# A change to a kernel

A Trainium2 kernel in raw Bass. Each change is traced through the code before it is run; then its result is given, and at the end why.

## The inputs

From the reference program:

~~~python
D_MODEL = 1024
BATCH = 1
SEQ = 256
DEPTH = 1
D_RNN = D_MODEL
N_RNN_BLOCKS = 8
RNN_BLOCK = D_RNN // N_RNN_BLOCKS
RNN_CONV_W = 4
LRU_C = 8.0
D_CONF = D_MODEL
CONF_CONV_W = 31
N_GROUPS = 4
EXPERTS_PER_GROUP = 8
N_EXPERTS = N_GROUPS * EXPERTS_PER_GROUP
TOP_K_IN_GROUP = 2
D_EXPERT = 256
RMS_EPS = 1e-6
LN_EPS = 1e-5
SPLITS = (D_RNN, 2 * D_RNN, 2 * D_RNN + D_CONF, 2 * D_RNN + 2 * D_CONF,
          2 * D_RNN + 2 * D_CONF + D_MODEL)
D_IN_PROJ = 2 * D_RNN + 2 * D_CONF + 2 * D_MODEL
kernel_name = "hawk_conformer_hmoe_block"
_drawn_inputs = setup_inputs
def setup_inputs(seed: int = 0) -> dict:
    key = jax.random.key(seed)
    ks = jax.random.split(key, 24)
    f32 = jnp.float32
    L = DEPTH
    def nrm(k, shape, scale):
        return jax.random.normal(k, shape, f32) * scale
    a0 = jax.random.uniform(ks[6], (L, D_RNN), f32, 0.9, 0.999)
    return {
        "x": jax.random.normal(ks[0], (BATCH, SEQ, D_MODEL), f32),
        "g_mix": 1.0 + nrm(ks[1], (L, D_MODEL), 0.01),
        "w_in": nrm(ks[2], (L, D_MODEL, D_IN_PROJ), D_MODEL ** -0.5),
        "rnn_conv_w": nrm(ks[3], (L, RNN_CONV_W, D_RNN), RNN_CONV_W ** -0.5),
        "rnn_conv_b": nrm(ks[4], (L, D_RNN), 0.01),
        "lru_w_r": nrm(ks[5], (L, N_RNN_BLOCKS, RNN_BLOCK, RNN_BLOCK), RNN_BLOCK ** -0.5),
        "lru_b_r": nrm(ks[7], (L, N_RNN_BLOCKS, RNN_BLOCK), 0.01),
        "lru_w_i": nrm(ks[8], (L, N_RNN_BLOCKS, RNN_BLOCK, RNN_BLOCK), RNN_BLOCK ** -0.5),
        "lru_b_i": nrm(ks[9], (L, N_RNN_BLOCKS, RNN_BLOCK), 0.01),
        "lru_a_param": jnp.log(a0) - jnp.log1p(-a0),
        "w_rnn_out": nrm(ks[10], (L, D_RNN, D_MODEL), D_RNN ** -0.5),
        "conf_conv_w": nrm(ks[11], (L, CONF_CONV_W, D_CONF), CONF_CONV_W ** -0.5),
        "conf_conv_b": nrm(ks[12], (L, D_CONF), 0.01),
        "conf_ln_g": 1.0 + nrm(ks[13], (L, D_CONF), 0.01),
        "conf_ln_b": nrm(ks[14], (L, D_CONF), 0.01),
        "w_conf_out": nrm(ks[15], (L, D_CONF, D_MODEL), D_CONF ** -0.5),
        "w_out": nrm(ks[16], (L, D_MODEL, D_MODEL), D_MODEL ** -0.5),
        "g_ffn": 1.0 + nrm(ks[17], (L, D_MODEL), 0.01),
        "w_group_router": nrm(ks[18], (L, D_MODEL, N_GROUPS), D_MODEL ** -0.5),
        "b_group_router": nrm(ks[19], (L, N_GROUPS), 0.01),
        "w_expert_router": nrm(ks[20], (L, D_MODEL, N_EXPERTS), D_MODEL ** -0.5),
        "b_expert_router": nrm(ks[21], (L, N_EXPERTS), 0.01),
        "w_gate": nrm(ks[22], (L, N_EXPERTS, D_MODEL, D_EXPERT), D_MODEL ** -0.5),
        "w_up": nrm(ks[23], (L, N_EXPERTS, D_MODEL, D_EXPERT), D_MODEL ** -0.5),
        "w_down": nrm(jax.random.fold_in(key, 99), (L, N_EXPERTS, D_EXPERT, D_MODEL), D_EXPERT ** -0.5),
        "g_final": 1.0 + nrm(jax.random.fold_in(key, 100), (D_MODEL,), 0.01),
    }
def setup_inputs(seed=0):
    import zlib
    import numpy as np
    out = dict(_drawn_inputs(seed))
    spreads = {}
    factors = {'g_mix': 12.03,
     'rnn_conv_b': 8.801,
     'lru_b_r': 36.98,
     'lru_b_i': 29.551,
     'conf_ln_g': 200.0,
     'conf_ln_b': 200.0,
     'b_group_router': 21.568,
     'b_expert_router': 64.0,
     'g_final': 181.31,
     'conf_conv_b': 8.0,
     'g_ffn': 8.0}
    for name, (base, spread) in spreads.items():
        noise = np.random.default_rng([zlib.crc32(name.encode()), seed]).standard_normal(out[name].shape)
        drawn = base * np.exp(spread * noise) if base else spread * noise
        out[name] = __import__('jax').numpy.asarray(drawn.astype(out[name].dtype))
    for name, factor in factors.items():
        out[name] = (out[name] * factor).astype(out[name].dtype)
    return out
~~~

## The kernel

This version passes the check below. Parts that the changes do not touch are left out, as marked.

~~~python
from contextlib import ExitStack
import concourse.bass as bass
from concourse import mybir
F32 = mybir.dt.float32
F32R = mybir.dt.float32r
BF16 = mybir.dt.bfloat16
I32 = mybir.dt.int32
ALU = mybir.AluOpType
ACT = mybir.ActivationFunctionType
ENG = mybir.EngineType
AX = mybir.AxisListType.X
P = 128
T = 256
TC = T // P
D = 1024
KC = D // P
CONVW = 31
RNNW = 4
# ... lines 19 to 24 left out
FE = 256
# ... lines 26 to 29 left out
PANEL = 2048
PN = PANEL // KC
SEG = D // PN
NMIX = 9 * SEG
UNITS = 6
RING = 8
SPAN = 4
SPAN_UNITS = SPAN * UNITS
# ... lines 38 to 45 stand in the diff
    shape = list(ap.shape)
    shape[axis] = n
    return ap.broadcast_to(shape)
def build(nc, x, g_mix, w_in, rnn_conv_w, rnn_conv_b, lru_w_r, lru_b_r, lru_w_i, lru_b_i, lru_a_param,
# ... lines 50 to 52 left out
    stack = ExitStack()
    mixer_mem = ExitStack()
    def sb(name, shape, dt=F32, where=None):
        return (where or stack).enter_context(nc.sbuf_tensor(name, shape, dt))
    def loop(engine, lo, hi):
        return nc.Fori(lo, hi, engines=(engine,), hint_back_edge=True)
# ... lines 59 to 64 stand in the diff
        with ExitStack() as alias:
            hres = sb("hres", [P, TC, D], F32, alias)
            actT = sb("actT", [P, KC, T], F32, alias)
        extra = sb("extra", [P, 2, PANEL])
        par = sb("par", [P, KC, NROW])
        ident = sb("ident", [P, P])
        ones = sb("ones", [P, P])
# ... lines 72 to 84 left out
        u_hi = sb("u_hi", [P, KC, T], F32R, mixer_mem)
        u_lo = sb("u_lo", [P, KC, T], F32R, mixer_mem)
        MIXER = [("bufG", 0), ("cpad", CONVW - 1), ("bufC", 0), ("bufA", RNNW - 1), ("gateA", 0),
                 ("bufB", 0), ("bufD", 0), ("gateB", 0)]
        with ExitStack() as alias:
            bufG, cpad, bufC, bufA, gateA, bufB, bufD, gateB = (
                sb(name, [P, KC, T + pad], F32, alias) for name, pad in MIXER)
# ... lines 92 to 102 stand in the diff
        ring_high = sb("ring_high", [P, 2 * (RING - LOW), PANEL], F32, moe_mem)
        with ExitStack() as alias:
            hg = sb("hg", [P, TC, D], F32, alias)
        xslot = sb("xslot", [P, KC, QUAD * SLOTS], F32, moe_mem)
        hn_hi = sb("hn_hi", [P, TC, D], F32R, moe_mem)
# ... lines 108 to 117 left out
        rt = sb("rt", [P, 12, TC, NE], F32, moe_mem)
        mask = sb("mask", [P, TC, NE], BF16, moe_mem)
        comb_hl = sb("comb_hl", [P, TC, NE, 2], F32R, moe_mem)
# ... lines 121 to 127 stand in the diff
        router_in = sem("router_in")
        gains_in = sem("gains_in")
        mixw_full = [sem(f"mixw_full{i}") for i in range(SEG)]
        ex_full = [sem(f"ex_full{i}") for i in range(RING)]
        extra_full = sem("extra_full")
        pe_h_in = sem("pe_h_in")
        out_done = sem("out_done")
        gp_step = sem("gp_step")
# ... lines 136 to 141 stand in the diff
        act_uT = sem("act_uT")
        dve_uT = sem("dve_uT")
        pe_par = sem("pe_par")
        par_ready = sem("par_ready")
        act_ssq = sem("act_ssq")
        dve_var = sem("dve_var")
# ... lines 148 to 153 stand in the diff
        act_tap = sem("act_tap")
        act_ctap = sem("act_ctap")
        dve_labs = sem("dve_labs")
        dve_lsc = sem("dve_lsc")
        pe_chunk = sem("pe_chunk")
        act_evac = sem("act_evac")
        dve_conv4 = sem("dve_conv4")
        pe_lru = sem("pe_lru")
        act_lru = sem("act_lru")
# ... lines 163 to 168 stand in the diff
        dve_norm = sem("dve_norm")
        act_silu = sem("act_silu")
        dve_yb = sem("dve_yb")
# ... lines 172 to 215 left out
        def rows_by_chunk(w):
            return w.rearrange("(k p) n -> p k n", p=P)
        win_v = rows_by_chunk(w_in[0])
# ... lines 219 to 224 stand in the diff
            return ring[:, 2 * u:2 * u + 2, :] if u < LOW else ring_high[:, 2 * (u - LOW):2 * (u - LOW) + 2, :]
        def slot_kn(t, s):
            return t[:, s, :].rearrange("p (k n) -> p k n", k=KC)
        param_rows = [(R_GMIX, g_mix), (R_CCW, conf_conv_w[0]), (R_RCW, rnn_conv_w[0]), (R_RCB, rnn_conv_b),
                      (R_CCB, conf_conv_b), (R_GFFN, g_ffn),
# ... lines 230 to 254 stand in the diff
                before = n - (SPAN_UNITS if n == EXTRA else RING)
                g, pair, part = first + before // UNITS, before % UNITS // 3, before % 3
                if part < 2:
                    sp.wait_ge((pe_gu_half, pe_gu)[part], g * 2 + (pair + 1))
                else:
                    sp.wait_ge(pe_down, g * 2 + (pair + 2))
            order = [(seg, p) for p in range(SEG) for seg in (SEG_CVAL, SEG_CGATE)]
            order += [(seg, p) for seg in (SEG_RNN, SEG_GELU, SEG_GA, SEG_GB, 6, 7, 8) for p in range(SEG)]
            for k in range(NMIX):
                if k >= SEG:
                    sp.wait_ge(pe_chunk, KC + 2 * (k - SEG + 1))
                seg, p = order[k]
                if seg < 6:
                    src = win_v[:, :, seg * D + p * PN: seg * D + (p + 1) * PN]
# ... lines 269 to 281 stand in the diff
            sp.dma_start(gfin[:, :], bcast(g_final.rearrange("(a d) -> a d", a=1), 0, P)).then_inc(gains_in, 16)
            load_unit((LOW + 1) // UNITS, LOW + 1)
            for p in (1, 3):
                sp.wait_ge(pe_wout, 2 * (p + 1))
                for s in (HI_SLOT + p, MIX_SLOT + p):
                    load_unit(0, s // 2)
            sp.wait_ge(pe_h_in, 1)
            load_unit(EXTRA // UNITS, EXTRA)
            sp.wait_ge(dve_rankT, 1)
            for q in range(NQ):
                sp.dma_start(rank_q[:, q, :], rankT[q * QUAD:(q + 1) * QUAD, :]).then_inc(rankq_in, 16)
# ... lines 293 to 296 left out
            sp.wait_ge(rounds_ready, 1)
# ... lines 298 to 302 left out
            for tc in range(TC):
                for half in range(2):
                    cols = slice(half * D // 2, (half + 1) * D // 2)
                    sp.wait_ge(dve_out, 2 * tc + half + 1)
                    sp.dma_start(out_v[:, tc, cols], hres[:, tc, cols]).then_inc(out_done, 16)
            sp.wait_ge(out_done, 16 * 2 * TC)
        @block.gpsimd
        def _(gp):
            n = [0]
            def link(ins):
                n[0] += 1
                ins.then_inc(gp_step, 1)
                gp.wait_ge(gp_step, n[0])
# ... lines 316 to 334 left out
            gp.memset(wslot[:, :], 0.0).then_inc(dve_ws, 1)
            gp.wait_ge(dve_ws, 1)
# ... lines 337 to 341 left out
            gp.wait_ge(mixw_full[SEG - 1], 16)
            gp.dma_start(lruw[:, 0, :, :], lru_w_r[0].rearrange("h i j -> i h j")).then_inc(lruw_in, 16)
            gp.dma_start(lruw[:, 1, :, :], lru_w_i[0].rearrange("h i j -> i h j")).then_inc(lruw_in, 16)
            gp.dma_start(wrt[:, :, 0:NG], rows_by_chunk(w_group_router[0])).then_inc(router_in, 16)
# ... lines 346 to 356 stand in the diff
            ready(ACT.Sqrt, 0)
            for tc in range(TC):
                act.wait_ge(x_in[tc], 16)
                act.activation(gateA[:, 4 * tc:4 * tc + 4, :].rearrange("p a b -> p (a b)"), hres[:, tc, :], ACT.Square,
# ... lines 361 to 363 left out
            for b in range(2):
                act.wait_ge(pe_uT, b + 1)
                act.activation(uT_pair(actT, b), ps[:, 4 + b, :], ACT.Copy).then_inc(act_uT, 1)
            for b in range(4):
                if b < 2:
                    act.wait_ge(pe_uT, b + 1)
# ... lines 370 to 382 stand in the diff
                               ).then_inc(act_whi, 1)
            def take_panel(k, func, dst, before=None):
                for m in (2 * k, 2 * k + 1):
                    c = m % KC
                    act.wait_ge(pe_chunk, KC + m + 1)
                    if before:
                        before(c)
                    act.activation(dst[:, c, 0:T], ps[:, m % 4, 0:T], func).then_inc(act_evac, 1)
            def take_ga(p):
                take_panel(K_GA + p, ACT.Sigmoid, gateA, before=lambda c: act.wait_ge(dve_cmul, c + 1))
            def take_gb(p):
                take_panel(K_GB + p, ACT.Sigmoid, gateB)
            def take_ya(p):
                take_panel(K_YA + p, ACT.Copy, bufD)
            for k in SPLIT[:3]:
                weight_hi(k)
            act.wait_ge(dve_labs, 1)
            act.activation(lsc[:, 1, :], lsc[:, 0, :], ACT.Exp, scale=-1.0).then_inc(act_lexp, 1)
# ... lines 401 to 440 stand in the diff
            for c in range(KC):
# ... lines 442 to 461 stand in the diff
            weight_hi(K_GA + 8)
            weight_hi(K_GA + 9)
            act.wait_ge(dve_lru, 4)
            act.activation(bufA_r[:, :, 0:T], bufG[:, :, :], ACT.Copy).then_inc(act_split, 1)
            take_gb(2)
            act.wait_ge(dve_cent, 1)
            act.activation(bufB[:, :, :], cpad[:, :, CONVW - 1:], ACT.Square).then_inc(act_sq, 1)
# ... lines 469 to 474 left out
            for c in range(KC):
                act.activation(bufC[:, c, :], cpad[:, c, CONVW - 1:], ACT.Silu, scale=par[:, c, R_LNG:R_LNG + 1],
                               bias=par[:, c, R_LNB:R_LNB + 1]).then_inc(act_silu, 1)
            act.wait_ge(act_silu, KC)
            for half in C_HALVES:
                act.activation(cpad_r[:, half, 0:T], bufC[:, half, :], ACT.Copy).then_inc(act_split, 1)
# ... lines 481 to 486 left out
            for p in range(SEG):
                weight_hi(K_YB + 2 + p)
                for c in (2 * p, 2 * p + 1):
                    act.wait_ge(dve_yb, 2 * c + 2)
                    act.activation(bufA_r[:, c, 0:T], gateA[:, c, :], ACT.Copy).then_inc(act_split, 1)
# ... lines 492 to 498 left out
            def take_hT(p):
                for c in (2 * p, 2 * p + 1):
                    act.wait_ge(pe_hT, c + 1)
                    act.activation(actT[:, c, :], ps[:, c % 2, 0:T], ACT.Copy).then_inc(act_hT, 1)
# ... lines 503 to 511 left out
            act.wait_ge(dve_hg, 2 * SEG)
# ... lines 513 to 522 left out
            def weighted_hi(pair, downs, weights):
                act.wait_ge(pe_down, downs)
                act.wait_ge(dve_ws, weights)
                act.activation(y_hi[:, :], ps[:, 6:8, :].rearrange("p a b -> p (a b)"), ACT.Copy,
                               scale=wslot[:, pair:pair + 1]).then_inc(act_yhi, 1)
            act.wait_ge(dve_rankT, 1)
            with loop(ENG.Activation, 0, n_rounds * NQ) as g:
                for c in range(KC // 2):
# ... lines 531 to 533 left out
                    act.activation(xslot[:, 2 * c:2 * c + 2, :].rearrange("p a b -> p (a b)"), ps[:, 4 + c % 2, :],
                                   ACT.Copy).then_inc(act_xslot, 1)
                weighted_hi(1, g * 2 + 1, g * 4 + 1)
                for pair in range(2):
                    act.wait_ge(pe_gu, g * 2 + (pair + 1))
                    act.activation(sgate[:, :], ps[:, 4, 0:FE], ACT.Silu).then_inc(act_sg, 1)
# ... lines 540 to 545 left out
            for half in range(2):
                act.wait_ge((pe_down_half, pe_down)[half], n_rounds * (2 * NQ) + half)
                act.activation(y_hi[:, half * 512:(half + 1) * 512], ps[:, 6 + half, :], ACT.Copy,
                               scale=wslot[:, 1:2]).then_inc(act_yhi, 1)
# ... lines 550 to 558 left out
        def _(v):
            n = [0]
            def step(ins):
                n[0] += 1
                ins.then_inc(dve_step, 1)
                return n[0]
            def link(ins):
                v.wait_ge(dve_step, step(ins))
            def weight_lo(k):
                v.wait_ge(act_whi, SPLIT.index(k) + 1)
                v.tensor_tensor(ring_r[:, MIX_SLOT + k % SEG, :], ring[:, MIX_SLOT + k % SEG, :],
                                ring_r[:, HI_SLOT + k % SEG, :].bitcast(F32), ALU.subtract).then_inc(dve_wlo, 1)
            def operand_lo(count, lo, full, hi):
                v.wait_ge(act_split, count - 1)
                v.tensor_tensor(lo, full, hi.bitcast(F32), ALU.subtract).then_inc(dve_split, 1)
            for tc in range(TC):
                v.wait_ge(act_ssq, tc + 1)
                v.tensor_scalar(stat[:, 2 + tc:3 + tc], stat[:, tc:tc + 1], 1.0 / D, RMS_EPS, ALU.mult, ALU.add
                                ).then_inc(dve_var, 1)
                v.wait_ge(act_std, tc + 1)
# ... lines 579 to 587 stand in the diff
            for b in range(4):
                v.wait_ge(act_evac, 2 * b + 2)
                v.tensor_tensor(uT_pair(u_lo, b), ps[:, 4 + b, :], uT_pair(u_hi, b).bitcast(F32), ALU.subtract
                                ).then_inc(dve_split, 1)
            weight_lo(SPLIT[0])
            v.wait_ge(pe_par, 1)
            v.tensor_copy(par[:, :, :].rearrange("p k r -> p (k r)"), ps[:, 7, 0:KC * NROW]).then_inc(par_ready, 1)
# ... lines 595 to 606 left out
            for odd in (17, 15, 13, 11, 9, 7, 5, 3):
                link(v.scalar_tensor_tensor(out=lsc[:, 6, :], in0=lsc[:, 6, :], scalar=1.0 / odd,
                                            in1=lsc[:, 5, :], op0=ALU.add, op1=ALU.mult))
            link(v.scalar_tensor_tensor(out=lsc[:, 6, :], in0=lsc[:, 6, :], scalar=1.0,
                                        in1=lsc[:, 4, :], op0=ALU.add, op1=ALU.mult))
# ... lines 612 to 683 stand in the diff
            centred = cpad[:, :, CONVW - 1:]
            v.wait_ge(pe_sum, 1)
            link(v.tensor_scalar(lnw[:, 0, :], ps[:, 4, 0:T], 1.0 / D, None, ALU.mult))
            v.tensor_tensor(centred, centred, bcast(lnw[:, 0:1, :], 1, KC), ALU.subtract).then_inc(dve_cent, 1)
            operand_lo(2, bufG_r[:, :, :], bufG[:, :, :], bufA_r[:, :, 0:T])
# ... lines 689 to 691 left out
            v.tensor_scalar(lnw[:, 1, :], ps[:, 5, 0:T], 1.0 / D, LN_EPS, ALU.mult, ALU.add).then_inc(dve_cent, 1)
            v.wait_ge(act_sq, 2)
            link(v.reciprocal(lnw[:, 0, :], lnw[:, 2, :]))
            v.tensor_tensor(centred, centred, bcast(lnw[:, 0:1, :], 1, KC), ALU.mult).then_inc(dve_norm, 1)
# ... lines 696 to 701 left out
            v.wait_ge(act_evac, 8 * KC)
            link(v.tensor_tensor(gateA[:, :, :], gateA[:, :, :], bufD[:, :, :], ALU.mult))
            for p in range(SEG):
                for c in (2 * p, 2 * p + 1):
                    v.wait_ge(pe_chunk, KC + 7 * KC + c + 1)
                    v.tensor_tensor(gateB[:, c, :], gateB[:, c, :], ps[:, c % 4, 0:T], ALU.mult).then_inc(dve_yb, 1)
                    v.wait_ge(dve_yb, 2 * c + 1)
                    v.tensor_tensor(gateA[:, c, :], gateA[:, c, :], gateB[:, c, :], ALU.add).then_inc(dve_yb, 1)
# ... lines 710 to 713 left out
            for p in range(SEG):
                for tc in range(TC):
                    v.wait_ge(pe_wout, 2 * p + tc + 1)
                    hcol = hres[:, tc, p * PN:(p + 1) * PN]
                    v.tensor_tensor(hcol, hcol, ps[:, 4 + tc, 0:PN], ALU.add).then_inc(dve_h, 1)
# ... lines 719 to 726 left out
                for tc in range(TC):
                    v.wait_ge(dve_h, 2 * p + tc + 1)
                    cols = slice(p * PN, (p + 1) * PN)
                    v.tensor_tensor(hg[:, tc, cols], hres[:, tc, cols], gffn[:, cols], ALU.mult).then_inc(dve_hg, 1)
            v.wait_ge(act_ssq, TC + 2 * SEG)
            link(v.tensor_reduce(stat[:, 0:2], ssp[:, :, :], AX, ALU.add))
            v.tensor_scalar(stat[:, 2:4], stat[:, 0:2], 1.0 / D, RMS_EPS, ALU.mult, ALU.add).then_inc(dve_var, 1)
# ... lines 734 to 736 left out
            def hn_low(tc, half):
                cols = slice(half * D // 2, (half + 1) * D // 2)
# ... lines 739 to 785 left out
            def fill_sel(q):
                for tc in range(TC):
                    ins = v.tensor_tensor(
# ... lines 789 to 816 left out
            hi = comb_hl[:, :, :, 0:1].rearrange("p t e a -> p t (e a)")
            lo = comb_hl[:, :, :, 1:2].rearrange("p t e a -> p t (e a)")
            link(v.tensor_copy(hi, rt[:, 10, :, :]))
            v.tensor_tensor(lo, rt[:, 10, :, :], hi.bitcast(F32), ALU.subtract).then_inc(dve_comb, 1)
# ... lines 821 to 824 left out
            def weighted_lo(pair, yhis):
                v.wait_ge(act_yhi, yhis)
                v.scalar_tensor_tensor(out=y_lo[:, :], in0=ps[:, 6:8, :].rearrange("p a b -> p (a b)"),
                                       scalar=wslot[:, pair:pair + 1], in1=y_hi[:, :].bitcast(F32),
                                       op0=ALU.mult, op1=ALU.subtract).then_inc(dve_ylo, 1)
            with loop(ENG.DVE, 0, n_rounds) as r:
                with loop(ENG.DVE, 0, NQ) as q:
                    g = r * NQ + q
                    weighted_lo(1, g * 2 + 1)
                    for pair in range(2):
# ... lines 835 to 840 left out
                        v.tensor_tensor(hid[:, :], sgate[:, :], ps[:, 4, FE:2 * FE], ALU.mult).then_inc(dve_hid, 1)
# ... lines 842 to 847 left out
                        else:
                            fill_sel(bass.ds((q + 1) * QUAD, QUAD)).then_inc(dve_sel, 1)
                v.wait_ge(dve_sel, (r + 1) * NQ + 1)
                v.tensor_scalar(rank[:, :, :], rank[:, :, :], -float(SLOTS), None, ALU.add).then_inc(dve_step, 1)
                v.wait_ge(dve_selT, (r + 1) * NQ)
                v.tensor_scalar(slot_no[:, :], slot_no[:, :], float(SLOTS), None, ALU.add).then_inc(dve_step, 1)
                v.wait_ge(dve_step, r * 2 + (own + 2))
            v.wait_ge(dve_ws, n_rounds * (4 * NQ) + 1)
            for half in range(2):
                cols = slice(half * 512, (half + 1) * 512)
# ... lines 858 to 861 left out
            for tc in range(TC):
# ... lines 863 to 868 left out
                for half in range(2):
                    cols = slice(half * 512, (half + 1) * 512)
# ... lines 871 to 873 left out
        @block.tensor
        def _(pe):
            def keep_warm(n, bank=5):
# ... lines 877 to 883 stand in the diff
                    last = pe.transpose(ps[:, 4 + c // 2, c % 2 * T + tc * P:c % 2 * T + (tc + 1) * P],
                                        u_tok[:, tc, c * P:(c + 1) * P], ident[:, :])
                    if tc == TC - 1 and c % 2:
# ... lines 887 to 893 stand in the diff
                                        ident[0:NROW, 0:NROW])
                last.then_inc(pe_par, 1)
            def whole_panel(s, p, first=False):
                pe.wait_ge(mixw_full[p], s * 16 + 16)
                w = slot_kn(ring, MIX_SLOT + p)
                for m in (2 * p, 2 * p + 1):
                    if not first:
                        pe.wait_ge(act_evac, s * KC + max(KC + m - 3, KC))
                    for k in range(KC):
                        if first and k % 2 == 0:
                            pe.wait_ge(act_uT if k < 4 else dve_uT, k % 4 // 2 + 1)
                        last = pe.matmul(ps[:, m % 4, 0:T], w[:, k, (m % 2) * P:(m % 2 + 1) * P],
                                         actT[:, k, :], start=(k == 0), stop=(k == KC - 1))
                    last.then_inc(pe_chunk, KC + 1 if first and m == 0 else 1)
            def split_products(dst, w_hi, w_lo, x_hi, x_lo, before=None):
                for k in range(KC):
                    if before:
                        before(k)
                    pe.matmul(dst, w_hi(k), x_hi(k), start=(k == 0), stop=False)
                    pe.matmul(dst, w_hi(k), x_lo(k), start=False, stop=False)
# ... lines 914 to 920 stand in the diff
                    cols = slice((m % 2) * P, (m % 2 + 1) * P)
                    split_products(ps[:, m % 4, 0:T], lambda c: w_hi[:, c, cols], lambda c: w_lo[:, c, cols],
                                   lambda c: x_hi[:, c, 0:T], lambda c: x_lo[:, c, 0:T]).then_inc(pe_chunk, 1)
            def evac_bank(m):
# ... lines 925 to 953 stand in the diff
                if k == K_YA - 1:
                    pe.wait_ge(act_sq, 1)
                    channel_sums(bufB, 5)
# ... lines 957 to 960 left out
            def yb_bank(m):
                m -= 2 * K_YB
                if m < 4:
                    pe.wait_ge(act_evac, 8 * KC + m - 3)
# ... lines 965 to 977 left out
            def logits(p):
                for c in (2 * p, 2 * p + 1):
                    pe.wait_ge(act_hT, c + 1)
                    for tc in range(TC):
                        last = pe.matmul(ps[:, 2 + tc, 0:NG + NE], actT[:, c, tc * P:(tc + 1) * P], wrt[:, c, :],
# ... lines 983 to 989 stand in the diff
                        pe.wait_ge(dve_h, 2 * (p - 1) + tc + 1)
                    tok = slice(tc * P, (tc + 1) * P)
                    split_products(ps[:, 4 + tc, 0:PN], lambda k: bufA_r[:, k, tok], lambda k: gateA_r[:, k, tok],
                                   lambda k: w_hi[:, k, :], lambda k: w_lo[:, k, :],
                                   before=(lambda k: pe.wait_ge(dve_split, 4 + 3 + k + 1)) if p == tc == 0 else None
# ... lines 995 to 1003 left out
            logits(SEG - 1).then_inc(pe_logit, 1)
# ... lines 1005 to 1126 left out
def kernel(**inputs):
# ... lines 1128 to 1136 left out
    shape = inputs["x"].shape
# ... lines 1138 to 1141 left out
~~~

## The check

Each version is built for the chip and then run in the instruction-level simulator with its race detector on. The run must end, and the outputs must be finite and agree with the reference within bounds. A version can fail by a data race, a semaphore race, a deadlock, NaN or inf, wrong values, a read of memory that it has not written, or a refusal by the build. The simulator fills memory that was never written with NaN and refuses most reads of bytes that still belong to an earlier tile.

## Change 1, to the kernel above

~~~diff
--- before.py
+++ after.py
@@ -38,8 +38,11 @@
 EXTRA = 20
 LOW = 6
 K_RNN, K_GELU, K_GA, K_GB, K_YA, K_YB, K_WOUT = (n * SEG for n in range(2, 9))
-SPLIT = [1, 2, 3] + list(range(K_GA, NMIX))
+SPLIT = list(range(1, NMIX))
+POOL_LO = range(SEG, K_GA)
+DVE_LO = [k for k in SPLIT if k not in POOL_LO]
 HI_SLOT, MIX_SLOT = SEG, 2 * SEG
+WLO_PARTS = 2
 R_GMIX, R_RCB, R_RCW, R_BR, R_BI, R_A, R_CCB, R_LNG, R_LNB, R_GFFN, R_CCW = 0, 1, 2, 6, 7, 8, 9, 10, 11, 12, 13
 NROW = R_CCW + CONVW
 def bcast(ap, axis, n):
@@ -59,6 +62,7 @@
     def sem(name):
         return stack.enter_context(nc.semaphore(name))
     with stack:
+        ps = stack.enter_context(nc.psum_tensor("ps", [P, 8, 512], F32))
         with ExitStack() as alias:
             ring = sb("ring", [P, 2 * LOW, PANEL], F32, alias)
         ring_r = sb("ring_r", [P, 2 * LOW, PANEL], F32R)
@@ -92,11 +96,11 @@
         bufG_r, cpad_r, bufC_r, bufA_r, gateA_r, _, _, _ = (
             sb(name + "_r", [P, KC, T + pad], F32R, mixer_mem) for name, pad in MIXER)
         vecs = bufB[0:NROW, 0:4, :].rearrange("p a b -> p (a b)")
-        gmix = bufD[:, 0:4, :].rearrange("p a b -> p (a b)")
+        gmix = bufD[0:1, 0:4, :].rearrange("p a b -> p (a b)")
+        gmix_all = ps[:, 0:2, :].rearrange("p a b -> p (a b)")
         u_tok = bufC[:, :, :].rearrange("p (t a) b -> p t (a b)", t=TC)
         lruw = gateB[:, :, :].rearrange("p (w a) (h j) -> p w (a h) j", w=2, h=2)
         lsc = sb("lsc", [P, 8, KC], F32, mixer_mem)
-        cacc = sb("cacc", [P, 2, T], F32, mixer_mem)
         lnw = sb("lnw", [P, 3, T], F32, mixer_mem)
         mixer_mem.close()
         moe_mem = stack
@@ -121,7 +125,6 @@
         rank = sb("rank", [P, TC, NE + QUAD], F32, moe_mem)
         rank_q = sb("rank_q", [QUAD, NQ, T], BF16, moe_mem)
         rankT = sb("rankT", [NE, T], BF16, moe_mem)
-        ps = stack.enter_context(nc.psum_tensor("ps", [P, 8, 512], F32))
         x_in = [sem(f"x_in{tc}") for tc in range(TC)]
         vec_in = sem("vec_in")
         lruw_in = sem("lruw_in")
@@ -136,6 +139,7 @@
         dve_step = sem("dve_step")
         act_step = sem("act_step")
         gmix_in = sem("gmix_in")
+        pe_gmix = sem("pe_gmix")
         dve_rstd = sem("dve_rstd")
         dve_utok = sem("dve_utok")
         pe_uT = sem("pe_uT")
@@ -148,6 +152,7 @@
         act_std = sem("act_std")
         act_whi = sem("act_whi")
         dve_wlo = sem("dve_wlo")
+        gp_wlo = sem("gp_wlo")
         act_split = sem("act_split")
         dve_split = sem("dve_split")
         act_lexp = sem("act_lexp")
@@ -163,6 +168,8 @@
         dve_lru = sem("dve_lru")
         dve_cmul = sem("dve_cmul")
         dve_conv = sem("dve_conv")
+        dve_tap = sem("dve_tap")
+        dve_rtap = sem("dve_rtap")
         pe_sum = sem("pe_sum")
         dve_cent = sem("dve_cent")
         act_sq = sem("act_sq")
@@ -219,6 +226,10 @@
         tail_v = [rows_by_chunk(w[0]) for w in (w_rnn_out, w_conf_out, w_out)]
         SEG_RNN, SEG_GELU, SEG_CVAL, SEG_CGATE, SEG_GA, SEG_GB = range(6)
         C_HALVES = (slice(0, KC // 2), slice(KC // 2, KC))
+        def conv_acc(i, j):
+            return ps[:, 6 + i % 2, j * T:(j + 1) * T]
+        def rnn_acc(i, j):
+            return ps[:, 4 + i % 2, j * T:(j + 1) * T]
         def uT_pair(t, b):
             return t[:, 2 * b:2 * b + 2, :].rearrange("p a b -> p (a b)")
         def unit(u):
@@ -230,25 +241,26 @@
                       (R_BR, lru_b_r.rearrange("l h j -> l (h j)")),
                       (R_BI, lru_b_i.rearrange("l h j -> l (h j)")), (R_A, lru_a_param),
                       (R_LNG, conf_ln_g), (R_LNB, conf_ln_b)]
+        param_parts = [(r + a, v[a:min(a + 16, v.shape[0]), :]) for r, v in param_rows for a in range(0, v.shape[0], 16)]
         block = stack.enter_context(nc.Block())
         @block.sync
         def _(sp):
             for tc in range(TC):
                 sp.dma_start(hres[:, tc, :], x_v[:, tc, :]).then_inc(x_in[tc], 16)
-            def load_unit(g, n):
+            def load_unit(g, n, quarters=range(4)):
                 pair, part = n % UNITS // 3, n % 3
                 dst, full = (extra[:, :, :], extra_full) if n == EXTRA else (unit(n % RING), ex_full[n % RING])
-                for j in range(2):
+                for quarter in quarters:
+                    j, h = quarter // 2, quarter % 2
                     e = g % NQ * QUAD + (2 * pair + j)
-                    for h in range(2):
-                        if part < 2:
-                            src = (w_gate, w_up)[h][0, bass.ds(e, 1), :, :].rearrange("a (k p) n -> p (a k) n", p=P)
-                            src = src[:, part * KC // 2:(part + 1) * KC // 2, :]
-                            d = dst.rearrange("p a (k n) -> p (a k) n", n=4 * FE)[:, :, (2 * j + h) * FE:(2 * j + h + 1) * FE]
-                        else:
-                            src = w_down[0, bass.ds(e, 1), :, :].rearrange("a (f p) n -> p (a f) n", p=P)[:, h, :]
-                            d = dst[:, j, h * D:(h + 1) * D]
-                        sp.dma_start(d, src).then_inc(full, 16)
+                    if part < 2:
+                        src = (w_gate, w_up)[h][0, bass.ds(e, 1), :, :].rearrange("a (k p) n -> p (a k) n", p=P)
+                        src = src[:, part * KC // 2:(part + 1) * KC // 2, :]
+                        d = dst.rearrange("p a (k n) -> p (a k) n", n=4 * FE)[:, :, (2 * j + h) * FE:(2 * j + h + 1) * FE]
+                    else:
+                        src = w_down[0, bass.ds(e, 1), :, :].rearrange("a (f p) n -> p (a f) n", p=P)[:, h, :]
+                        d = dst[:, j, h * D:(h + 1) * D]
+                    sp.dma_start(d, src).then_inc(full, 16)
             def place_free(first, n):
                 if n % SPAN_UNITS == (EXTRA + RING) % SPAN_UNITS:
                     return
@@ -269,13 +281,13 @@
                 else:
                     src = tail_v[seg - 6][:, :, p * PN:(p + 1) * PN]
                 sp.dma_start(slot_kn(ring, MIX_SLOT + k % SEG), src).then_inc(mixw_full[k % SEG], 16)
-                if k == 0:
-                    for r, v in param_rows[:5]:
+                if k == 1:
+                    for r, v in param_parts:
                         sp.dma_start(vecs[r:r + v.shape[0], :], v).then_inc(vec_in, 16)
-                if k in (K_RNN, K_RNN + SEG // 2):
-                    load_unit(0, (k - K_RNN) // 2)
-                if k == K_YB + 1:
-                    load_unit(LOW // UNITS, LOW)
+                if K_RNN <= k < K_GA:
+                    load_unit(0, (k - K_RNN) // 4, ((k - K_RNN) % 4,))
+                if K_YB <= k < K_WOUT:
+                    load_unit(LOW // UNITS, LOW, (k - K_YB,))
             sp.wait_ge(pe_chunk, KC + 8 * KC)
             sp.wait_ge(dve_yb, 1)
             sp.dma_start(gffn[:, :], bcast(g_ffn, 0, P)).then_inc(gains_in, 16)
@@ -346,11 +358,16 @@
             gp.dma_start(wrt[:, :, NG:], rows_by_chunk(w_expert_router[0])).then_inc(router_in, 16)
             gp.dma_start(brt[:, 0:NG], bcast(b_group_router, 0, P)).then_inc(router_in, 16)
             gp.dma_start(brt[:, NG:], bcast(b_expert_router, 0, P)).then_inc(router_in, 16)
+            for k in POOL_LO:
+                gp.wait_ge(act_whi, SPLIT.index(k) + 1)
+                for part in range(WLO_PARTS):
+                    cols = slice(part * PANEL // WLO_PARTS, (part + 1) * PANEL // WLO_PARTS)
+                    gp.tensor_tensor(ring_r[:, MIX_SLOT + k % SEG, cols], ring[:, MIX_SLOT + k % SEG, cols],
+                                     ring_r[:, HI_SLOT + k % SEG, cols].bitcast(F32), ALU.subtract
+                                     ).then_inc(gp_wlo, 1)
         @block.scalar
         def _(act):
-            act.dma_start(gmix, bcast(g_mix, 0, P)).then_inc(gmix_in, 16)
-            for r, v in param_rows[5:]:
-                act.dma_start(vecs[r:r + v.shape[0], :], v).then_inc(vec_in, 16)
+            act.dma_start(gmix, g_mix).then_inc(gmix_in, 16)
             def ready(func, n):
                 act.activation(stat[:, 16 + n:17 + n], ones[:, 0:1], func)
             act.wait_ge(gp_step, 2)
@@ -370,13 +387,13 @@
                 else:
                     act.wait_ge(dve_uT, b - 1)
                 act.activation(uT_pair(u_hi, b), ps[:, 4 + b, :], ACT.Copy).then_inc(act_evac, 2)
-            def take_conformer(i):
-                for b in range(4):
-                    act.wait_ge(pe_chunk, i * 4 + (KC + b + 1))
-                    c = bass.ds(i * 2 + b % 2, 1)
-                    d = cpad[:, c, CONVW - 1:] if b < 2 else gateA[:, c, :]
-                    act.activation(d.rearrange("p a b -> p (a b)"), ps[:, b, 0:T],
-                                   ACT.Copy if b < 2 else ACT.Sigmoid).then_inc(act_evac, 1)
+            def take_conformer(k):
+                for j in range(2):
+                    c = k // 2 * 2 + j
+                    act.wait_ge(pe_chunk, KC + 2 * k + j + 1)
+                    d = cpad[:, c, CONVW - 1:] if k % 2 == 0 else gateA[:, c, :]
+                    act.activation(d, ps[:, (2 * k + j) % 4, 0:T], ACT.Copy if k % 2 == 0 else ACT.Sigmoid
+                                   ).then_inc(act_evac, 1)
             def weight_hi(k):
                 act.wait_ge(mixw_full[k % SEG], 16 * (k // SEG + 1))
                 act.activation(ring_r[:, HI_SLOT + k % SEG, :], ring[:, MIX_SLOT + k % SEG, :], ACT.Copy
@@ -401,40 +418,47 @@
             ready(ACT.Sigmoid, 3)
             def first_taps(i):
                 act.wait_ge(dve_cmul, i * 2 + 2)
+                if i >= 2:
+                    act.wait_ge(dve_conv, (i - 1) * 2)
                 for c in (2 * i, 2 * i + 1):
-                    act.activation(bufC[:, c, :], cpad[:, c, 0:T], ACT.Identity, scale=par[:, c, R_CCW:R_CCW + 1],
+                    act.activation(conv_acc(i, c % 2), cpad[:, c, 0:T], ACT.Identity, scale=par[:, c, R_CCW:R_CCW + 1],
                                    bias=par[:, c, R_CCB:R_CCB + 1]).then_inc(act_ctap, 1)
             def take_rnn(i):
-                for b in range(4):
-                    c = i * 4 + b
+                if i >= 2:
+                    act.wait_ge(dve_conv4, (i - 1) * 2)
+                for c in (2 * i, 2 * i + 1):
+                    b = c % 4
                     act.wait_ge(pe_chunk, 3 * KC + c + 1)
                     act.activation(bufA[:, c, RNNW - 1:], ps[:, b, 0:T], ACT.Copy).then_inc(act_evac, 1)
                     act.wait_ge(act_evac, 3 * KC + c + 1)
-                    act.activation(bufB[:, c, :], bufA[:, c, 0:T], ACT.Identity, scale=par[:, c, R_RCW:R_RCW + 1],
+                    act.activation(rnn_acc(i, c % 2), bufA[:, c, 0:T], ACT.Identity, scale=par[:, c, R_RCW:R_RCW + 1],
                                    bias=par[:, c, R_RCB:R_RCB + 1]).then_inc(act_tap, 1)
             act.wait_ge(gp_step, 7)
-            take_conformer(0)
-            first_taps(0)
-            with loop(ENG.Activation, 1, SEG - 1) as i:
-                take_conformer(i)
-            first_taps(1)
-            take_conformer(SEG - 1)
-            first_taps(2)
-            take_rnn(0)
-            take_rnn(1)
-            for p in range(SEG):
-                if p >= 2:
-                    weight_hi(K_GA + p - 2)
-                take_panel(K_GELU + p, ACT.Gelu_apprx_tanh, bufG)
-            weight_hi(K_GA + 2)
-            take_ga(0)
+            for k in range(K_GA):
+                if k < K_RNN:
+                    take_conformer(k)
+                elif k < K_GELU:
+                    take_rnn(k - K_RNN)
+                else:
+                    take_panel(k, ACT.Gelu_apprx_tanh, bufG)
+                if k == 1:
+                    first_taps(0)
+                if k == 5:
+                    first_taps(1)
+                if k == K_RNN + 1:
+                    first_taps(2)
+                if k == K_GELU:
+                    first_taps(3)
+                if k >= 1:
+                    weight_hi(k + 3)
             for m in range(2 * KC):
                 c, w = m // 2, m % 2
                 act.wait_ge(pe_lru, m + 1)
                 row = (R_BR, R_BI)[w]
-                act.activation((bufC, bufD)[w][:, c, :], ps[:, 4 + m % 4, 0:T], ACT.Sigmoid,
+                act.activation((bufC, bufD)[w][:, c, :], ps[:, m % 4, 0:T], ACT.Sigmoid,
                                bias=par[:, c, row:row + 1]).then_inc(act_lru, 1)
             weight_hi(K_GA + 3)
+            take_ga(0)
             act.wait_ge(dve_lsc, 1)
             act.wait_ge(act_lru, 2 * KC)
             act.wait_ge(dve_conv4, KC)
@@ -442,20 +466,20 @@
                 act.activation(bufA[:, c, 0:T], bufC[:, c, :], ACT.Tanh, scale=lsc[:, 7, c:c + 1]
                                ).then_inc(act_lru, 1)
             weight_hi(K_GA + 4)
-            take_ga(1)
             for c in range(KC):
                 act.wait_ge(act_lru, 2 * KC + c + 1)
                 act.activation(bufC[:, c, :], bufC[:, c, :], ACT.Exp, scale=lsc[:, 7, c:c + 1]
                                ).then_inc(act_lru, 1)
+            take_ga(1)
             weight_hi(K_GA + 5)
-            take_ga(2)
-            weight_hi(K_GA + 6)
-            take_ga(3)
             act.wait_ge(dve_lru, 1)
             act.wait_ge(act_lru, 4 * KC)
             act.activation(bufB[:, :, :], bufC[:, :, :], ACT.Square).then_inc(act_lru, 1)
+            take_ga(2)
             act.wait_ge(dve_lru, 2)
             act.activation(bufA[:, :, 0:T], bufB[:, :, :], ACT.Sqrt, scale=-1.0).then_inc(act_lru, 1)
+            weight_hi(K_GA + 6)
+            take_ga(3)
             weight_hi(K_GA + 7)
             take_gb(0)
             take_gb(1)
@@ -579,9 +603,9 @@
                 v.reciprocal(stat[:, 6 + tc:7 + tc], stat[:, 4 + tc:5 + tc]).then_inc(dve_rstd, 1)
                 v.wait_ge(dve_rstd, tc + 1)
                 if tc == 0:
-                    v.wait_ge(gmix_in, 16)
+                    v.wait_ge(pe_gmix, 1)
                 v.scalar_tensor_tensor(out=u_tok[:, tc, :], in0=hres[:, tc, :], scalar=stat[:, 6 + tc:7 + tc],
-                                       in1=gmix, op0=ALU.mult, op1=ALU.mult).then_inc(dve_utok, 1)
+                                       in1=gmix_all, op0=ALU.mult, op1=ALU.mult).then_inc(dve_utok, 1)
             for b in (2, 3):
                 v.wait_ge(pe_uT, b + 1)
                 v.tensor_copy(uT_pair(actT, b), ps[:, 4 + b, :]).then_inc(dve_uT, 1)
@@ -612,72 +636,55 @@
             link(v.tensor_scalar(lsc[:, 3, :], a_par, 0.0, LRU_C, ALU.min, ALU.mult))
             v.scalar_tensor_tensor(out=lsc[:, 7, :], in0=lsc[:, 6, :], scalar=-2.0 * LRU_C,
                                    in1=lsc[:, 3, :], op0=ALU.mult, op1=ALU.add).then_inc(dve_lsc, 1)
-            def conv(lo, hi, src, acc, dst, taps, w_row, b_row, before, done, between={}, first=0, start=None):
-                per = 2 * (taps - 1 - first)
-                base = n[0] - lo * per
-                with loop(ENG.DVE, lo, hi) as i:
-                    before(i)
-                    for k in range(first, taps):
-                        if k in between:
-                            between[k](i)
-                        for j in range(2):
-                            c = bass.ds(i * 2 + j, 1)
-                            s = src[:, c, k:k + T].rearrange("p a b -> p (a b)")
-                            a, d = (x(c, j).rearrange("p a b -> p (a b)") for x in (acc, dst))
-                            w = par[:, c, w_row + k:w_row + k + 1].rearrange("p a b -> p (a b)")
-                            if k == 0:
-                                b = par[:, c, b_row:b_row + 1].rearrange("p a b -> p (a b)")
-                                ins = v.tensor_scalar(a, s, w, b, ALU.mult, ALU.add)
-                            else:
-                                if k > first:
-                                    v.wait_ge(dve_step, i * per + (base + 2 * (k - 1 - first) + j + 1))
-                                ins = v.scalar_tensor_tensor(out=d if k == taps - 1 else a, in0=s, scalar=w,
-                                                             in1=start(c) if start and k == first else a, op0=ALU.mult, op1=ALU.add)
-                            ins.then_inc(done if k == taps - 1 else dve_step, 1)
-                n[0] += per * (hi - lo)
             def gated(i):
                 v.wait_ge(act_evac, i * 4 + (KC + 4))
-                for j in range(2):
-                    cc = bass.ds(i * 2 + j, 1)
-                    c = cpad[:, cc, CONVW - 1:].rearrange("p a b -> p (a b)")
-                    v.tensor_tensor(c, c, gateA[:, cc, :].rearrange("p a b -> p (a b)"), ALU.mult
+                for c in (2 * i, 2 * i + 1):
+                    v.tensor_tensor(cpad[:, c, CONVW - 1:], cpad[:, c, CONVW - 1:], gateA[:, c, :], ALU.mult
                                     ).then_inc(dve_cmul, 1)
-            def conformer_conv(lo, hi, before, **how):
-                conv(lo, hi, cpad, lambda c, j: cacc[:, j:j + 1, :], lambda c, j: cpad[:, c, CONVW - 1:],
-                     CONVW, R_CCW, R_CCB, before, dve_conv, **how)
+            def conformer_conv(i, between):
+                v.wait_ge(act_ctap, i * 2 + 2)
+                for k in range(1, CONVW):
+                    if k in between:
+                        between[k]()
+                    for j in range(2):
+                        c = 2 * i + j
+                        if k > 1:
+                            v.wait_ge(dve_tap, i * 2 * (CONVW - 2) + 2 * (k - 2) + j + 1)
+                        v.scalar_tensor_tensor(out=cpad[:, c, CONVW - 1:] if k == CONVW - 1 else conv_acc(i, j),
+                                               in0=cpad[:, c, k:k + T], scalar=par[:, c, R_CCW + k:R_CCW + k + 1],
+                                               in1=conv_acc(i, j), op0=ALU.mult, op1=ALU.add
+                                               ).then_inc(dve_conv if k == CONVW - 1 else dve_tap, 1)
+            def rnn_conv(i):
+                v.wait_ge(act_tap, i * 2 + 2)
+                for k in range(1, RNNW):
+                    for j in range(2):
+                        c = 2 * i + j
+                        if k > 1:
+                            v.wait_ge(dve_rtap, i * 2 * (RNNW - 2) + 2 * (k - 2) + j + 1)
+                        v.scalar_tensor_tensor(out=bufB[:, c, :] if k == RNNW - 1 else rnn_acc(i, j),
+                                               in0=bufA[:, c, k:k + T], scalar=par[:, c, R_RCW + k:R_RCW + k + 1],
+                                               in1=rnn_acc(i, j), op0=ALU.mult, op1=ALU.add
+                                               ).then_inc(dve_conv4 if k == RNNW - 1 else dve_rtap, 1)
+            def input_gate():
+                v.wait_ge(act_lru, 2 * KC)
+                v.wait_ge(dve_conv4, KC)
+                v.tensor_tensor(bufD[:, :, :], bufD[:, :, :], bufB[:, :, :], ALU.mult).then_inc(dve_lru, 1)
             v.wait_ge(gp_step, 14)
             gated(0)
-            how = dict(first=1, start=lambda c: bufC[:, c, :].rearrange("p a b -> p (a b)"),
-                       between={20: lambda i: gated(i + 1)})
-            conformer_conv(0, 1, lambda i: v.wait_ge(act_ctap, 2), **how)
-            def tap_and_sums(i):
-                v.wait_ge(act_ctap, i * 2 + 2)
-                v.wait_ge(dve_conv, i * 2)
-            conformer_conv(1, 3, tap_and_sums, **how)
-            conv(0, KC // 2, bufA, lambda c, j: bufB[:, c, :], lambda c, j: bufB[:, c, :], RNNW, R_RCW, R_RCB,
-                 lambda i: v.wait_ge(act_tap, i * 2 + 2), dve_conv4, first=1)
-            weight_lo(K_GA + 0)
-            weight_lo(K_GA + 1)
-            def input_and_sums(i):
-                v.wait_ge(dve_cmul, KC)
-                v.wait_ge(dve_conv, KC - 2)
-            conformer_conv(3, 4, input_and_sums, between={5: lambda i: weight_lo(K_GA + 2), 18: lambda i: weight_lo(K_GA + 3),
-                                          24: lambda i: weight_lo(K_GA + 4)})
-            v.wait_ge(act_lru, 2 * KC)
-            v.wait_ge(dve_conv4, KC)
-            v.tensor_tensor(bufD[:, :, :], bufD[:, :, :], bufB[:, :, :], ALU.mult).then_inc(dve_lru, 1)
-            weight_lo(K_GA + 5)
+            conformer_conv(0, {20: lambda: gated(1)})
+            conformer_conv(1, {20: lambda: gated(2), 26: lambda: gated(3)})
+            conformer_conv(2, {4: lambda: rnn_conv(0), 10: lambda: rnn_conv(1), 17: lambda: rnn_conv(2),
+                               25: lambda: rnn_conv(3)})
+            conformer_conv(3, {17: input_gate})
             v.wait_ge(act_lru, 4 * KC + 1)
             v.scalar_tensor_tensor(out=bufB[:, :, :], in0=bufB[:, :, :], scalar=1.0, in1=bufA[:, :, 0:T],
                                    op0=ALU.add, op1=ALU.mult).then_inc(dve_lru, 1)
-            weight_lo(K_GA + 6)
             v.wait_ge(act_lru, 4 * KC + 2)
             v.tensor_tensor(bufD[:, :, :], bufD[:, :, :], bufA[:, :, 0:T], ALU.mult).then_inc(dve_lru, 1)
             v.wait_ge(dve_lru, 3)
             for c in range(KC):
                 last = step(v.tensor_tensor_scan(bufB[:, c, :], bufC[:, c, :], bufD[:, c, :], 0.0,
                                                  ALU.mult, ALU.add))
-            weight_lo(K_GA + 7)
             v.wait_ge(dve_step, last)
             v.wait_ge(act_evac, 5 * KC)
             v.tensor_tensor(bufG[:, :, :], bufG[:, :, :], bufB[:, :, :], ALU.mult).then_inc(dve_lru, 1)
@@ -877,7 +884,12 @@
                 for _ in range(n):
                     pe.matmul(ps[:, bank, 0:P], ones[:, :], ones[:, :], start=True, stop=True)
             pe.wait_ge(gp_step, 3)
-            keep_warm(12, bank=3)
+            keep_warm(7, bank=3)
+            pe.wait_ge(gmix_in, 16)
+            for b in range(2):
+                last = pe.matmul(ps[:, b, :], ones[0:1, :], gmix[:, b * 512:(b + 1) * 512], start=True, stop=True)
+            last.then_inc(pe_gmix, 1)
+            keep_warm(5, bank=3)
             for tc in range(TC):
                 pe.wait_ge(dve_utok, tc + 1)
                 for c in range(KC):
@@ -887,7 +899,7 @@
                         last.then_inc(pe_uT, 1)
             keep_warm(1, bank=3)
             def parameter_columns():
-                pe.wait_ge(vec_in, 16 * 11)
+                pe.wait_ge(vec_in, 16 * len(param_parts))
                 pe.wait_ge(dve_split, 4)
                 for c in range(KC):
                     last = pe.transpose(ps[:, 7, c * NROW:(c + 1) * NROW], vecs[:, c * P:(c + 1) * P],
@@ -914,7 +926,10 @@
                     last = pe.matmul(dst, w_lo(k), x_hi(k), start=False, stop=(k == KC - 1))
                 return last
             def split_panel(k, x_hi, x_lo, before):
-                pe.wait_ge(dve_wlo, SPLIT.index(k) + 1)
+                if k in POOL_LO:
+                    pe.wait_ge(gp_wlo, WLO_PARTS * (POOL_LO.index(k) + 1))
+                else:
+                    pe.wait_ge(dve_wlo, DVE_LO.index(k) + 1)
                 w_hi, w_lo = slot_kn(ring_r, HI_SLOT + k % SEG), slot_kn(ring_r, MIX_SLOT + k % SEG)
                 for m in (2 * k, 2 * k + 1):
                     before(m)
@@ -925,29 +940,30 @@
                 pe.wait_ge(act_evac, KC + max(m - 3, 0))
             whole_panel(0, 0, first=True)
             parameter_columns()
-            for k in SPLIT[:3]:
+            for k in range(1, K_GA):
                 split_panel(k, u_hi, u_lo, evac_bank)
-            with loop(ENG.PE, 1, K_GA // SEG) as s:
-                for p in range(SEG):
-                    whole_panel(s, p)
-            def recurrence_gates():
-                pe.wait_ge(lruw_in, 32)
-                for m in range(2 * KC):
-                    c, w = m // 2, m % 2
-                    if w == 0:
-                        pe.wait_ge(dve_conv4, c + 1)
-                    if m >= 4:
-                        pe.wait_ge(act_lru, m - 3)
-                    pe.matmul(ps[:, 4 + m % 4, 0:T], lruw[:, w, c, :], bufB[:, c, :], start=True, stop=True
-                              ).then_inc(pe_lru, 1)
+            pe.wait_ge(lruw_in, 32)
+            for m in range(2 * KC):
+                c, w = m // 2, m % 2
+                if w == 0:
+                    pe.wait_ge(dve_conv4, c + 1)
+                if m < 4:
+                    evac_bank(2 * K_GA + m)
+                else:
+                    pe.wait_ge(act_lru, m - 3)
+                pe.matmul(ps[:, m % 4, 0:T], lruw[:, w, c, :], bufB[:, c, :], start=True, stop=True
+                          ).then_inc(pe_lru, 1)
+            def ga_bank(m):
+                if m < 2 * K_GA + 4:
+                    pe.wait_ge(act_lru, 2 * KC - 3 + m - 2 * K_GA)
+                else:
+                    evac_bank(m)
             def channel_sums(src, bank):
                 for c in range(KC):
                     last = pe.matmul(ps[:, bank, 0:T], ones[:, :], src[:, c, :], start=(c == 0), stop=(c == KC - 1))
                 last.then_inc(pe_sum, 1)
             for k in range(K_GA, K_YA):
-                split_panel(k, u_hi, u_lo, evac_bank)
-                if k == K_GA:
-                    recurrence_gates()
+                split_panel(k, u_hi, u_lo, ga_bank)
                 if k == K_GB:
                     pe.wait_ge(dve_conv, KC)
                     channel_sums(cpad[:, :, CONVW - 1:], 4)
@@ -983,7 +999,7 @@
                                          start=(c == 0), stop=(c == KC - 1))
                 return last
             for p in range(SEG):
-                pe.wait_ge(dve_wlo, SPLIT.index(K_WOUT + p) + 1)
+                pe.wait_ge(dve_wlo, DVE_LO.index(K_WOUT + p) + 1)
                 w_hi, w_lo = slot_kn(ring_r, HI_SLOT + p), slot_kn(ring_r, MIX_SLOT + p)
                 for tc in range(TC):
                     if p:
~~~

### Trace

1. Hunks in order.
- Constants: `SPLIT = list(range(1, NMIX))`, `POOL_LO = range(SEG, K_GA)`, `DVE_LO`, `WLO_PARTS = 2`.
- `ps` is allocated earlier; `gmix` becomes one row of bufD and `gmix_all` PSUM banks 0 and 1; `cacc` is dropped.
- New semaphores: pe_gmix, gp_wlo, dve_tap, dve_rtap.
- `conv_acc` uses banks 6/7, `rnn_acc` banks 4/5.
- Sync: `param_parts`, and `load_unit` split into quarters.
- GpSimd: low parts for POOL_LO. Scalar: gmix row DMA, unrolled k loop, first taps into PSUM, take_ga calls moved.
- Vector: both convolutions rewritten, `input_gate` added, several `weight_lo` calls removed.
- Tensor: gmix broadcast, split panels 1..15, recurrence gates in banks 0..3, `ga_bank`, `DVE_LO` indices.

2. Constants. KC=8, PN=256, SEG=4, NMIX=36. K_RNN=8, K_GELU=12, K_GA=16, K_GB=20, K_YA=24, K_YB=28, K_WOUT=32. POOL_LO is 4..15, and DVE_LO is [1,2,3,16,...,35].

3. gmix broadcast. Do banks 0/1 clash? PE writes them, then increments pe_gmix; the vector op waits `pe_gmix, 1` and reads only one PSUM operand. Meanwhile PE writes bank 3 (keep_warm) and banks 4..7 (transposes). Panel 0 rewrites bank 0 only after PE waited `dve_utok` 2. The matmul takes K=1 from `ones[0:1,:]` and a 512-column fp32 output, which is exactly one bank. No conflict.

4. Parameters. There are 11 entries, and the 31-row one splits in 16+15, giving 12 DMAs. PE waits `16 * len(param_parts)` = 192, which matches. They are issued at k=1, before any pe_chunk wait on sync.

5. Scalar conformer loop. act_evac stands at 8 after the four u_hi copies. k=0 and k=1 bring it to 12, which equals gated(0)'s KC+4. `first_taps(0)` then waits dve_cmul 2. gated(1) needs 16, reached at k=3; first_taps(1) comes at k=5. gated(2) needs 20 (k=5) and gated(3) 24 (k=7). first_taps(2) at k=9 needs cmul 6 and dve_conv 2; first_taps(3) at k=12 needs cmul 8 and dve_conv 4. The dve_cmul and dve_conv counts are supplied by gated(0), which precedes conformer_conv(0), and by conformer_conv(0) and (1), so nothing circular arises here.

6. PSUM accumulators. Can the scalar engine overwrite bank 6 while the vector engine uses it? first_taps(2) waits dve_conv 2, which is the end of convolution 0; while convolution 1 runs in bank 7, bank 6 is free. rnn_acc behaves the same: take_rnn(2) waits dve_conv4 2. rnn_conv(0) sits in convolution 2 at tap 4, which needs act_ctap 6 from k=9, earlier than k=10. The order holds.

7. Tap counts. dve_tap receives 29*2=58 per pair, and the base is `i * 2 * (CONVW - 2)` = 58i. k=2, j=0 waits 58i+1 and k=30, j=1 waits 58i+58. dve_rtap receives 4 per pair, with waits 4i+1..4i+4. Both agree, so each read-after-write on the vector engine has a completion wait.

8. GpSimd low parts. `gp.wait_ge(act_whi, SPLIT.index(k) + 1)` gives k, and weight_hi runs 1,2,3, then k+3 for k=1..15, that is 4..18. Each panel adds 2 to gp_wlo; PE waits 2 for k=4 and 24 for k=15. The next load into that MIX slot waits pe_chunk for panel k, so its bytes are free. The operands are SBUF only, as GpSimd requires. The HI slot is rewritten only after mixw_full of k, whose DMA waited for panel k-4 on PE.

9. Recurrence gates. PE reaches them after panel 15. m=0 waits act_evac KC+29 and m=3 waits KC+32=40; the scalar loop supplies 40 after k=15. m>=4 wait act_lru m-3. bufB comes from dve_conv4, complete within convolution 2. The 16 sigmoids then raise act_lru to 16. Next, `weight_hi(K_GA + 3)` needs load 19, which waits pe_chunk 8+32=40, and panel 15 gives that. Then `take_ga(0)` waits pe_chunk 8+32+1=41.

10. PE at panel 16. k=16 is not in POOL_LO, so the wait is `pe.wait_ge(dve_wlo, DVE_LO.index(k) + 1)` = 4. Which instruction makes the fourth increment? dve_wlo is incremented only by the vector engine's `weight_lo`. Panels 1, 2, 3 account for three: `weight_lo(SPLIT[0])` is printed, and the two others fall in the unprinted lines before the lsc chain, since the old PE order needed them first.

11. The removed block. It held weight_lo for K_GA+0, +1, +2, +3, +4 (the last three inside convolution 3), then +5, +6 and +7. The added lines hold none: `conformer_conv(3, {17: input_gate})`, then the act_lru 33 wait, the bufB product, the act_lru 34 wait, the bufD product, the scan and the bufG product. GpSimd covers only 4..15. Panels 16..23 therefore have nobody to form their low part.

12. Could an unprinted line supply it? The hunk replaces old lines 612 to 683 completely. The old code performed 16..23 inside it with a counting semaphore in SPLIT order, so calls for 16..23 elsewhere would have been duplicates. A later weight_lo (panel 24 on) would count as the fourth increment, but stands behind `v.wait_ge(pe_sum, 1)`. pe_sum is incremented by channel_sums at k=K_GB=20, beyond the stopped panel 16.

13. The cycle. PE waits dve_wlo 4 with the value 3. Scalar waits pe_chunk 41 in take_ga(0), before the Tanh, Exp and Square steps. Vector completes convolution 3 (input_gate needs only act_lru 16 and dve_conv4 8) and then waits act_lru 4*KC+1=33, with the value at 16. Sync, for k=20, waits pe_chunk KC+34=42. No engine can move, whatever the timing.

14. Remaining places. Units 0 and 1 load by quarters for k=8..15 into ring slots 0..3, apart from HI 4..7 and MIX 8..11. Unit 6's earlier first quarter lies at k=28, after the stop. `ga_bank` for m=32..35 waits act_lru 13..16, consistent with the bank rotation.

15. Weighing. Everything up to panel 15 and the recurrence gates appears ordered. The missing low parts of panels 16..23 stop PE on every schedule, before any output exists. The forecast is a hang, first met at PE's dve_wlo wait for panel 16.

Verdict before the run: it deadlocks (chance of passing: 3 in 100).

### Result

The version deadlocked.

~~~text
DeadlockException: Deadlock detected!
simulate(): machine quiescent with 15 timeline(s) still parked — deadlock:
  Core 0: PE waits for DVE, DVE waits for ACT, ACT waits for PE.
  The program has branches, so an instruction said to be still to come may never run.
  Core 0: PE is stuck at I-3036 (EventSemaphore, just before kernel.py:924): dve_wlo (Sem137) is 3 and must be >= 4. DVE I-1812 (Tensor
~~~

## Trying a fix

Steps 10 to 13 of the trace found this fault: PE's wait for `dve_wlo` >= 4 with value 3 is panel 16's, and no instruction forms the low parts of panels 16 to 23. The PE, DVE, ACT ring in the message is step 13's.

~~~diff
--- before.py
+++ after.py
@@ -676,8 +676,12 @@
             conformer_conv(2, {4: lambda: rnn_conv(0), 10: lambda: rnn_conv(1), 17: lambda: rnn_conv(2),
                                25: lambda: rnn_conv(3)})
-            conformer_conv(3, {17: input_gate})
+            conformer_conv(3, {4: lambda: weight_lo(K_GA + 0), 8: lambda: weight_lo(K_GA + 1),
+                               12: lambda: weight_lo(K_GA + 2), 17: input_gate,
+                               21: lambda: weight_lo(K_GA + 3), 25: lambda: weight_lo(K_GA + 4)})
+            weight_lo(K_GA + 5)
             v.wait_ge(act_lru, 4 * KC + 1)
             v.scalar_tensor_tensor(out=bufB[:, :, :], in0=bufB[:, :, :], scalar=1.0, in1=bufA[:, :, 0:T],
                                    op0=ALU.add, op1=ALU.mult).then_inc(dve_lru, 1)
+            weight_lo(K_GA + 6)
             v.wait_ge(act_lru, 4 * KC + 2)
             v.tensor_tensor(bufD[:, :, :], bufD[:, :, :], bufA[:, :, 0:T], ALU.mult).then_inc(dve_lru, 1)
@@ -686,4 +690,5 @@
                 last = step(v.tensor_tensor_scan(bufB[:, c, :], bufC[:, c, :], bufD[:, c, :], 0.0,
                                                  ALU.mult, ALU.add))
+            weight_lo(K_GA + 7)
             v.wait_ge(dve_step, last)
             v.wait_ge(act_evac, 5 * KC)
~~~

The eight calls raise `dve_wlo` from 4 to 11 in `DVE_LO` order. Panels 16 to 20 need nothing later from the vector engine; the call for panel 21 precedes the wait for Square, and 22 follows `dve_lru` 2, which Sqrt needs. Panel 23's high part needs panel 19 only. No count or space changes. The remaining risk is a fault after panel 15 that the deadlock hid, perhaps tied to left-out lines. Chance of passing: 86 in 100.

The patched version passed the check.

The pass confirms that the eight calls are the missing producers, and that nothing behind panel 16 fails this check; the patched version was not run on a chip. It cures the fault, but returns these subtractions to the vector engine, which the change had relieved of them; the GpSimd share stays. The calls for 16 to 20 could also stand directly after convolution 3; their places inside it were not tested apart. The eight calls raise `dve_wlo` from 3 to 11; 4 is the value after the first of them. On "Panel 23's high part needs panel 19 only": `weight_hi(K_GA + 7)` also stands behind Sqrt, which waits for `dve_lru` 2.

## Why change 1 failed

The rule comes from the code: for every awaited count, enough increments must be reachable without that wait having passed. Before the change, the removed block called `weight_lo` for each of these panels in `SPLIT` order, and PE indexed the same list. A chip would hang too, since an unsatisfiable semaphore wait is a hang there; the Trainium skill's page "Debugging Trainium Hangs" lists it as a usual cause.

The trace in hindsight. The forecast of a hang was right. Steps 10 and 11 decided it, and both hold.

Step 10 rested on left-out lines for the `weight_lo` calls of panels 2 and 3; the reported value 3 agrees with it. Step 12 inferred that no unprinted line covers 16..23; the stuck wait shows that none did so in time for panel 16, and the patched version passes with one call added for each of the eight. The failing run reached no further than panel 16, so it left the later banks and the later quarter load of step 14 open. The patched version passes with them.

To carry over. When a change moves per-panel work between engines, list for each panel index which engine still produces it, and compare that list with the range that selects the consumer's semaphore, both for the calls removed and for the loop added.
